# A change to a kernel

A Trainium2 kernel in raw Bass. Each change is traced through the code before it is run; then its result is given, and at the end why.

## The inputs

From the reference program:

~~~python
D_MODEL = 1024
BATCH = 1
SEQ = 2048
DEPTH = 1
DEC_BATCH = 8
DEC_SEQ = 4
PAST_LEN = 4096
PAGE_SIZE = 128
HEAD_DIM = 64
D_ATT = D_MODEL // 2
N_HEADS = D_ATT // HEAD_DIM
N_KV_HEADS = 2
IDX_HEADS = 4
IDX_DIM = 64
TOPK_MAX = 256
Q_BLOCK = 128
N_BUCKETS = 32
MAX_DISTANCE = 128
D_SSD = D_MODEL - D_ATT
SSD_HEAD_DIM = 64
SSD_HEADS = D_SSD // SSD_HEAD_DIM
SSD_GROUPS = 2
D_STATE = 64
CONV_W = 4
CONV_DIM = D_SSD + 2 * SSD_GROUPS * D_STATE
SSD_CHUNK = 128
N_EXPERT_GROUPS = 4
EXPERTS_PER_GROUP = 8
N_EXPERTS = N_EXPERT_GROUPS * EXPERTS_PER_GROUP
TOP_K_INNER = 2
D_EXPERT = D_MODEL // 2
ROW_BLOCK = 128
EPS = 1e-6
SPLIT_SIZES = (D_ATT, N_KV_HEADS * HEAD_DIM, N_KV_HEADS * HEAD_DIM, IDX_HEADS * IDX_DIM, IDX_DIM, IDX_HEADS, D_SSD, CONV_DIM, SSD_HEADS)
IN_DIM = D_ATT + 4 * N_KV_HEADS * HEAD_DIM // 2 + IDX_HEADS * IDX_DIM + IDX_DIM + IDX_HEADS + D_SSD + CONV_DIM + SSD_HEADS
kernel_name = 'hymba_dsa_ssd_hier_moe_step'
~~~

The reference program's inputs, by name, type and shape:

~~~text
x_prompt: float32 [1, 2048, 1024]
x_sample: float32 [8, 4, 1024]
cache_k: float32 [1, 320, 128, 2, 64]
cache_v: float32 [1, 320, 128, 2, 64]
cache_kidx: float32 [1, 320, 128, 64]
state_conv: float32 [1, 8, 3, 768]
state_ssm: float32 [1, 8, 8, 64, 64]
page_table: int32 [8, 32]
rel_bias: float32 [32, 8]
norm1_w: float32 [1, 1024]
w_in: float32 [1, 1024, 2380]
conv_w: float32 [1, 4, 768]
conv_b: float32 [1, 768]
dt_bias: float32 [1, 8]
a_log: float32 [1, 8]
d_skip: float32 [1, 8]
ssd_norm_w: float32 [1, 512]
w_out: float32 [1, 1024, 1024]
norm2_w: float32 [1, 1024]
w_router_group: float32 [1, 1024, 4]
b_router_group: float32 [1, 4]
w_router_expert: float32 [1, 1024, 32]
b_router_expert: float32 [1, 32]
w_gate: float32 [1, 32, 1024, 512]
w_up: float32 [1, 32, 1024, 512]
w_down: float32 [1, 32, 512, 1024]
norm_f_w: float32 [1024]
~~~

## The kernel

This version passes the check below. Parts that the changes do not touch are left out, as marked.

~~~python
from contextlib import ExitStack
import numpy as np
import concourse.bass as bass
from concourse import mybir
F32 = mybir.dt.float32
I32 = mybir.dt.int32
U32 = mybir.dt.uint32
BF16 = mybir.dt.bfloat16
ALU = mybir.AluOpType
ACT = mybir.ActivationFunctionType
AX = mybir.AxisListType
ds = bass.ds
P = 128
D = 1024
KD = D // P
SEQ = 2048
DEC_B, DEC_T = 8, 4
DEC = DEC_B * DEC_T
TOK = SEQ + DEC
TILES = SEQ // P
# ... lines 21 to 24 left out
HD = 64
HEADS, KVH, IDXH = 8, 2, 4
TOPK = 256
SSD_H, SSD_G, STATE = 8, 2, 64
CONV_DIM = 768
CT = CONV_DIM // P
XBC0, Z0, DT0 = 1604, 1092, 2372
IN_DIM = 2380
NEXP = 32
NGRP = 4
DE = 512
# ... lines 36 to 40 left out
GROUP = 4
GW = GROUP * P
NG = TILES // GROUP
BUCKETS = 32
BITS = 31
FREE = 2
# ... lines 47 to 55 left out
def constants():
# ... lines 57 to 95 left out
    cols, at = {}, 0
# ... lines 97 to 107 left out
class Alloc:
# ... lines 109 to 117 left out
    def sb(self, name, shape, dt=F32):
        return self.ctx.enter_context(self.nc.sbuf_tensor(f"{self.stage}_{name}", shape, dt))
    def ps(self, name, shape=(P, 512), dt=F32):
        return self.ctx.enter_context(self.nc.psum_tensor(f"{self.stage}_{name}", list(shape), dt))
    def sem(self, name):
        sem = self.nc.alloc_semaphore(name=f"{self.stage}_{name}")
        self.sems.append(sem)
        return sem
# ... lines 126 to 134 left out
def project(nc, io, keep):
    with Alloc(nc, "pj") as a:
        w = a.sb("w", [P, KD, IN_DIM])
        x = a.sb("x", [P, GROUP, D])
        junk = keep["xs"][:, 0:D]
        xT = a.sb("xT", [P, KD, GW])
        stage = a.sb("stage", [P, 2, GW])
# ... lines 142 to 148 stand in the diff
        n1 = a.sb("n1", [P, KD])
        cw = a.sb("cw", [P, CT, 5])
        ssq = a.sb("ssq", [P, GROUP])
        ms = a.sb("ms", [P, GROUP])
# ... lines 153 to 158 stand in the diff
        bits_i = a.sb("bits_i", [P, 2 * (BITS + 1)], I32)
        ub, xb, cand, took = (a.sb(n, [P, GROUP], I32) for n in ("ub", "xb", "cand", "took"))
# ... lines 161 to 163 left out
        rb, rb31 = a.sb("rb", [BUCKETS, HEADS]), a.sb("rb31", [BUCKETS, HEADS])
        rl = U[:, 0:IDXH * 512].rearrange("p (h n) -> p h n", h=IDXH)
        hits = [U[:, n * (MASKN // 2):(n + 1) * (MASKN // 2)].bitcast(BF16) for n in range(GROUP)]
        eq, cum = U[:, 0:MASKN], U[:, MASKN:2 * MASKN]
        vec = U[:, 0:HEADS * 384].rearrange("p (h c) -> p h c", c=384)
        rbb = sc[0:BUCKETS, 0:HEADS * P].rearrange("p (h c) -> p h c", c=P)
        tp = [a.ps(f"tp{n}") for n in range(2)]
        cm = [a.ps(f"cm{n}") for n in range(2)]
        rw = [a.ps(f"rw{n}") for n in range(2)]
# ... lines 173 to 194 stand in the diff
            at = sum(keys(h, j) for j in range(s))
            return sc[:, at:at + keys(h, s)]
        def blocks_before(h, s, kc):
            return GROUP * sum(range(1, h + 1)) + s * (h + 1) + kc
        def width(h, s, kc):
            return GW if kc < h else P * (s + 1)
# ... lines 201 to 205 left out
        def _(sp):
# ... lines 207 to 209 left out
            sp.dma_start(rb31[:], io["rel_bias"][BUCKETS - 1:BUCKETS, :].to_broadcast([BUCKETS, HEADS])).then_inc(par_in, 16)
# ... lines 211 to 213 left out
            for j in range(4):
                sp.dma_start(cw[:, :, j], io["conv_w"][0, j].rearrange("(m p) -> p m", p=P), allow_slow_non_contiguous=True).then_inc(bits_in, 16)
            sp.dma_start(cw[:, :, 4], io["conv_b"][0].rearrange("(m p) -> p m", p=P), allow_slow_non_contiguous=True).then_inc(bits_in, 16)
            sp.dma_start(bits_i[:], io["bitrow"]).then_inc(bits_in, 16)
            for k in range(KD):
                sp.dma_start(w[:, k, Z0:IN_DIM], io["w_in"][0, k * P:(k + 1) * P, Z0:IN_DIM]).then_inc(w_b, 16)
# ... lines 220 to 226 stand in the diff
                        sp.wait_ge(turned, 2 * (n - GROUP + 1))
                        sp.dma_start(x[:, s, :], xp[0, n * P:(n + 1) * P, :]).then_inc(x_in[s], 16)
                if g + 1 == NG:
                    sp.wait_ge(turned, 2 * NG * GROUP)
# ... lines 231 to 233 left out
                for m in range(4):
                    sp.wait_ge(cm_free, FREE + use_chunk(g, m) + 1)
                    sp.dma_start(io["qT"][m][:, t0:t0 + GW], stage[:, m % 2, :]).then_inc(st_out[m % 2], 16)
                if g + 1 == NG:
                    sp.wait_ge(cm_free, FREE + use_chunk(g, 6) + 1)
                    for m in range(2):
                        sp.dma_start(io["qiT"][m][:, t0:t0 + GW], qis[:, m, :]).then_inc(qi_st, 16)
                for m in range(CT):
                    sp.wait_ge(silud, CT * g + m + 1)
                    sp.dma_start(io["xactT"][m, :, t0:t0 + GW], act[:, m % 2, :]).then_inc(act_out[m % 2], 16)
                for s in range(GROUP):
                    n = g * GROUP + s
                    r0 = n * P
                    sp.wait_ge(rw_free, FREE + n + 1)
                    sp.dma_start(io["k_prompt"].rearrange("l b t g d -> (l b t) (g d)")[r0:r0 + P, :], rows[:, s, :]).then_inc(row_out_st[s], 16)
                    sp.dma_start(io["v_prompt"].rearrange("l b t g d -> (l b t) (g d)")[r0:r0 + P, :], keep["V"][:, n, :]).then_inc(row_out_st[s], 16)
# ... lines 250 to 255 stand in the diff
            sp.dma_start(io["v_sample"].rearrange("l b t g d -> (l b t) (g d)"), keep["V"][0:DEC, n, :]).then_inc(last_out, 16)
            sp.dma_start(io["kidx_sample"].rearrange("l b t d -> (l b t) d"), kid[0:DEC, 0, :]).then_inc(last_out, 16)
# ... lines 258 to 260 left out
            for b in range(DEC_B):
                sp.dma_start(io["conv_sample"][0, b], xtail[b * DEC_T + 1:(b + 1) * DEC_T, :]).then_inc(last_out, 16)
            sp.wait_ge(last_out, 16 * (4 + DEC_B))
            for i in range(2):
                sp.wait_ge(st_out[i], 16 * 2 * NG)
                sp.wait_ge(act_out[i], 16 * CT // 2 * NG)
                sp.wait_ge(z_out[i], 16 * 2 * NG)
# ... lines 268 to 295 stand in the diff
            v.memset(cnt[:], 0.0)
            v.memset(zero[:], 0.0)
# ... lines 298 to 300 left out
            v.tensor_copy(rbb, bc(rb[:].unsqueeze(2), [BUCKETS, HEADS, P])).then_inc(rb_ok, 1)
            v.sem_inc(xt_ready, FREE)
            v.sem_inc(rw_free, FREE)
# ... lines 304 to 313 stand in the diff
                        v.wait_ge(turned, 2 * (g * GROUP + s) + hf + 1)
                        v.tensor_tensor(xT[:, 4 * hf:4 * hf + 4, s * P:s * P + parts],
                                        tp[hf][:].rearrange("p (k t) -> p k t", t=P)[:, :, 0:parts],
                                        bc(n1[:, 4 * hf:4 * hf + 4].unsqueeze(2), [P, 4, parts]), ALU.mult).then_inc(xt_ready, 1)
            def taps(m, src, dst):
                v.tensor_scalar(dst, src(0), cw[:, m, 0:1], cw[:, m, 4:5], ALU.mult, ALU.add)
# ... lines 320 to 335 stand in the diff
                if n >= GROUP:
                    v.wait_ge(row_out_st[s], 48 * (n // GROUP))
                src = rw[s % 2]
                v.tensor_copy(rows[0:parts, s, :], src[0:parts, 0:128])
                v.tensor_copy(keep["V"][0:parts, n, :], src[0:parts, 128:256])
                v.tensor_copy(kid[0:parts, s, :], src[0:parts, 256:320])
                v.tensor_scalar(keep["widx"][0:parts, n, :], src[0:parts, 320:324], 0.0625, None, ALU.mult)
                v.tensor_copy(keep["dtr"][0:parts, n, :], src[0:parts, 324:332]).then_inc(rw_free, 1)
            def raw_out(n):
                v.wait_ge(raw_done, n + 1)
                dst = ctail if n < 2 else xtail
                rws = 3 if n < 2 else DEC
                v.tensor_copy(dst[:, (n % 2) * 384:(n % 2) * 384 + 384], zp[n % 2][0:rws, 0:384]).then_inc(raw_free, 1)
            def index_scores(h, s):
                row = row_of(h, s)
                for kc in range(h + 1):
                    wd = width(h, s, kc)
                    dst = row[:, GW * kc:GW * kc + wd]
                    v.drain()
                    if kc == h:
                        if s:
                            v.memset(dst[:, 0:P * s], 0.0)
                        v.tensor_scalar(dst[:, P * s:wd], keep["before"], LOW, None, ALU.mult)
# ... lines 359 to 365 stand in the diff
                            v.scalar_tensor_tensor(dst, rl[:, hd, 0:wd], weight, dst, ALU.mult, ALU.add).then_inc(sc_ok, 1)
            def count(h, tiles, op):
                for s in tiles:
                    v.tensor_scalar(hits[s][:, 0:keys(h, s)], row_of(h, s), cand[:, s:s + 1].bitcast(F32), None, op, ALU.add, accum_out=cnt[:, s:s + 1])
# ... lines 370 to 384 left out
            def steps(h, k0, k1):
                for k in range(k0, k1):
                    v.scalar_tensor_tensor(cand[:], ub[:], bits_i[:, k:k + 1], xb[:], ALU.bitwise_or, ALU.bitwise_xor)
                    v.drain().then_inc(cand_ok, 1)
                    count(h, by_vector(h), ALU.is_lt)
                    v.drain()
                    v.wait_ge(acnt_ok, BITS * h + k + 1)
                    v.tensor_tensor(took[:], cnt[:], lim[:], ALU.is_le)
                    v.drain()
                    shift = bits_i[:, BITS + 1 + k:BITS + 2 + k]
                    v.scalar_tensor_tensor(ub[:], took[:], shift, ub[:], ALU.logical_shift_left, ALU.bitwise_or)
                    v.drain()
            def masks(h):
                mine = slice(by_scalar(h)[0], GROUP)
                part = slice(0, GROUP - mine.start)
                v.tensor_tensor(cand[:], ub[:], xb[:], ALU.bitwise_xor)
                v.drain()
                count(h, by_scalar(h), ALU.is_gt)
                v.drain()
                v.tensor_scalar(took[:, mine], cnt[:, mine], float(TOPK), None, ALU.is_ge)
                v.tensor_scalar(lo16[:, part], ub[:, mine], 0xFFFF, None, ALU.bitwise_and)
                v.tensor_scalar(hi16[:, part], ub[:, mine], 16, None, ALU.logical_shift_right)
                v.drain()
                v.tensor_tensor(lo16[:, part], lo16[:, part], took[:, mine], ALU.add)
                v.drain()
                v.tensor_scalar(took[:, mine], lo16[:, part], 16, None, ALU.logical_shift_right)
                v.tensor_scalar(lo16[:, part], lo16[:, part], 0xFFFF, None, ALU.bitwise_and)
                v.drain()
                v.tensor_tensor(hi16[:, part], hi16[:, part], took[:, mine], ALU.add)
                v.drain()
                v.tensor_scalar(hi16[:, part], hi16[:, part], 16, None, ALU.logical_shift_left)
                v.drain()
                v.tensor_tensor(ub[:, mine], hi16[:, part], lo16[:, part], ALU.bitwise_or)
                v.drain()
                v.tensor_tensor(cand[:, mine], ub[:, mine], xb[:, mine], ALU.bitwise_xor)
                if h == 0:
                    v.memset(cand[:, 0:TOPK // P].bitcast(F32), -3.0e38)
                v.drain()
                count(h, range(GROUP), ALU.is_gt)
                v.tensor_scalar(low[:], cand[:].bitcast(F32), 0.5 * LOW, None, ALU.max)
                v.drain()
                v.tensor_scalar(need[:], cnt[:], -1.0, float(TOPK), ALU.mult, ALU.add)
                v.drain()
                for s in range(GROUP):
                    n = keys(h, s)
# ... lines 430 to 436 stand in the diff
                v.tensor_copy(vec[:, h, :], zp[h % 2][:, 0:384]).then_inc(vec_cp, 1)
            v.wait_ge(bits_in, 16 * 6)
            for g in range(NG):
                h = g - 1
                if g:
                    turned_out(g, P, GROUP)
                    if h:
                        v.wait_ge(mask_st, 16 * GROUP * h)
# ... lines 445 to 476 stand in the diff
                taps(m, lambda j: xw[:, m, :, j:j + DEC_T], keep["xactd"][:, m, :].rearrange("p (b t) -> p b t", t=DEC_T))
            row_out(NG * GROUP, 0, DEC)
            raw_out(2)
            raw_out(3)
            masks(NG - 2)
        @block.scalar
        def _(act_e):
            act_e.wait_ge(normed, 1)
            act_e.sem_inc(cm_free, FREE)
            act_e.sem_inc(z_free, FREE)
            def squares(g, parts, subs):
                for s in range(subs):
                    act_e.drain()
                    act_e.wait_ge(x_in[s], 16 * g + 16)
                    act_e.activation(junk[0:parts, :], x[0:parts, s, :], ACT.Square, accum_out=ssq[0:parts, s:s + 1]).then_inc(sq, 1)
            def evac(g, m):
                u = use_chunk(g, m)
                dec = g == NG
                width_ = DEC if dec else GW
                t0 = SEQ if dec else GW * g
                act_e.wait_ge(cm_done, u + 1)
                src = cm[u % 2][:, 0:width_]
                scale = 1.0
                if m < 4:
                    scale = HD ** -0.5
                    dst = keep["qTd"][:, m, :] if dec else stage[:, m % 2, :]
                    if not dec and 2 * g + m // 2:
                        act_e.wait_ge(st_out[m % 2], 16 * (2 * g + m // 2))
                elif m == 4:
                    dst = keep["kT"][:, t0:t0 + width_]
                elif m < 7:
                    dst = keep["qiTd"][:, m - 5, :] if dec else qis[:, m - 5, :]
                elif m == 7:
                    dst = keep["kiT"][:, t0:t0 + width_]
                elif dec:
                    dst = xdec[:, m - 8, :].rearrange("p (b j) -> p b j", j=7)[:, :, 3:7]
                    src = src.rearrange("p (b t) -> p b t", t=DEC_T)
# ... lines 514 to 524 stand in the diff
                act_e.wait_ge(z_done, n + 1)
# ... lines 526 to 540 stand in the diff
                    for s in by_scalar(h):
                        act_e.activation(hits[s][:, 0:keys(h, s)], row_of(h, s), ACT.Sign, bias=cand[:, s:s + 1].bitcast(F32),
                                         scale=-1.0, accum_out=cnt[:, s:s + 1])
                    act_e.drain().then_inc(acnt_ok, 1)
# ... lines 545 to 582 stand in the diff
            act_e.activation(keep["zd"][:], zp[0][0:DEC, :], ACT.Copy).then_inc(z_free, 1)
        @block.tensor
        def _(pe):
            pe.wait_ge(keep["const_in"], keep["const_n"])
            ident = keep["ident"]
            def turn(n, s, parts):
                pe.wait_ge(normed, n + 2)
                for hf in range(2):
                    pe.wait_ge(xt_ready, 2 * n + hf + 1)
                    for k in range(4):
                        mm = pe.transpose(tp[hf][:, k * P:k * P + parts], x[0:parts, s, (4 * hf + k) * P:(4 * hf + k + 1) * P],
                                          ident[0:parts, 0:parts])
                    mm.then_inc(turned, 1)
            def chan_cols(m):
                if m < 4:
                    return (HD * m, 256 + HD * m), HD
# ... lines 599 to 623 stand in the diff
                    for k in range(KD):
                        mm = pe.matmul(rw[s % 2][0:parts, o:o + c1 - c0], xT[:, k, s * P:s * P + parts], w[:, k, c0:c1],
                                       start=(k == 0), stop=(k == KD - 1))
                mm.then_inc(rw_done, 1)
                pe.wait_ge(z_free, n + 1)
# ... lines 629 to 636 left out
            pe.wait_ge(rb_ok, 1)
            for h in range(HEADS):
                if h >= 2:
                    pe.wait_ge(vec_cp, h - 1)
                pe.matmul(zp[h % 2][:, 0:384], rbb[:, h, :], keep["bucket_prompt"][0:BUCKETS, :], start=True, stop=True).then_inc(vec_ok, 1)
                if h == 1:
                    for s in range(GROUP):
                        turn(s, s, P)
            for g in range(NG):
                if g:
# ... lines 647 to 661 stand in the diff
            pe.wait_ge(z_free, FREE + n)
            raw_xbc(0, GW - 3, GW)
            raw_xbc(1, GW - 3, GW)
            pe.wait_ge(sc_in, 16)
            for m in range(CT):
                pe.wait_ge(raw_free, m + 1) if m < 2 else pe.wait_ge(st_copied, m - 1)
                pe.transpose(zp[m % 2][:, 0:3 * DEC_B], scst[:, m * P:(m + 1) * P], ident[0:3 * DEC_B, 0:3 * DEC_B]).then_inc(st_turned, 1)
            turn(n, 0, DEC)
            pe.wait_ge(xt_ready, 2 * n + 2 + FREE)
            for m in range(14):
                chunk(NG, m, DEC)
            pe.wait_ge(st_copied, CT)
            token_major(n, 0, DEC)
            pe.wait_ge(z_free, FREE + n + 1)
            raw_xbc(2, 0, DEC)
            raw_xbc(3, 0, DEC)
def ssd_prompt(nc, io, keep):
    with Alloc(nc, "sp") as a:
# ... lines 680 to 682 left out
        after = a.sb("after", [P, P])
# ... lines 684 to 703 left out
        xw = a.sb("xw", [P, SSD_H, HD])
# ... lines 705 to 711 left out
        rstd = a.sb("rstd", [P, 2])
        yo_sb = a.sb("yo_sb", [P, 2, 512])
        S = a.sb("S", [P, H2, HD])
# ... lines 715 to 719 left out
        turned, scaled, brow_ok, tri_ok, seg_ok, dec_ok, w_ok, yo_ok, yd_ok, st_ok, s_new, silu_ok, y_raw, sq_ok, ms_ok, pow_ok, y_ok, y_stored = (
            a.sem(n) for n in ("turned", "scaled", "brow_ok", "tri_ok", "seg_ok", "dec_ok", "w_ok", "yo_ok", "yd_ok", "st_ok",
                               "s_new", "silu_ok", "y_raw", "sq_ok", "ms_ok", "pow_ok", "y_ok", "y_stored"))
# ... lines 723 to 749 left out
        def _(pool):
# ... lines 751 to 756 left out
            def power(c):
                pool.wait_ge(ms_ok, c + 1)
                pool.tensor_tensor(rstd[:], ms[:], half[:], ALU.pow).then_inc(pow_ok, 1)
# ... lines 760 to 801 left out
        def _(v):
# ... lines 803 to 837 left out
            hd = [P, SSD_H, HD]
# ... lines 839 to 848 left out
            def chunk(j, b, more):
                c = 2 * j + b
                per = lambda t: bc(t[:, ds(c, 1), :].squeeze(1).unsqueeze(2), hd)
                v.wait_ge(brow_ok, c + 1)
                for n in range(2):
                    v.wait_ge(dec_ok, 2 * c + n + 1)
                    g3 = bc(pb[:, P + n * P:2 * P + n * P].unsqueeze(1), [P, 4, P])
                    v.tensor_tensor(dec[:, 4 * n:4 * n + 4, :], dec[:, 4 * n:4 * n + 4, :], g3, ALU.mult).then_inc(w_ok, 1)
                v.wait_ge(yo_ok, c + 1)
                v.tensor_tensor(y[:], pyo[:].rearrange("p (h d) -> p h d", d=HD), per(eacs), ALU.mult)
                for g in range(2):
                    gs = slice(HD * g, HD * g + HD)
                    v.tensor_tensor(S[gs], S[gs], bc(cdec[gs, ds(c, 1), H2 * g:H2 * g + H2].squeeze(1).unsqueeze(2), [HD, H2, HD]), ALU.mult)
                v.drain()
                v.tensor_tensor(y[:], y[:], xD[:], ALU.add)
                v.wait_ge(st_ok, c + 2)
                v.tensor_tensor(S[:], S[:], pst[:, 0:256].rearrange("p (h d) -> p h d", d=HD), ALU.add).then_inc(s_new, 1)
                v.drain()
                v.wait_ge(yd_ok, c + 2)
                v.tensor_tensor(y[:], y[:], pyd[:].rearrange("p (h d) -> p h d", d=HD), ALU.add)
                v.drain()
                v.wait_ge(silu_ok, c + 1)
                v.tensor_tensor(y[:], y[:], zc[:, b, :].rearrange("p (h d) -> p h d", d=HD), ALU.mult).then_inc(y_raw, 1)
                if more:
                    scale(c + 1)
                v.wait_ge(sq_ok, 2 * c + 2)
                v.tensor_scalar(ms[:], ssq[:], 1.0 / 256, EPS, ALU.mult, ALU.add).then_inc(ms_ok, 1)
                v.wait_ge(pow_ok, c + 1)
                v.wait_ge(y_stored, c + 1)
                for g in range(2):
                    ins = v.scalar_tensor_tensor(yo_sb[:, b, 256 * g:256 * g + 256], y[:, 4 * g:4 * g + 4, :].rearrange("p h d -> p (h d)"),
                                                 rstd[:, g:g + 1], normw[:, 256 * g:256 * g + 256], ALU.mult, ALU.mult)
                ins.then_inc(y_ok, 1)
                v.drain()
# ... lines 883 to 945 left out
def ssd_sample(nc, io, keep):
    with Alloc(nc, "sd") as a:
# ... lines 948 to 953 left out
        S = a.sb("S", [P, B8, 256])
# ... lines 955 to 963 left out
        xdt, xw, xD, y = (a.sb(n, [R, SSD_H, HD]) for n in ("xdt", "xw", "xD", "y"))
        junk, ssq, ms, rstd, yo = a.sb("junk", [R, 256]), a.sb("ssq", [R, 2]), a.sb("ms", [R, 2]), a.sb("rstd", [R, 2]), a.sb("yo", [R, 512])
# ... lines 966 to 1018 left out
        def _(v):
# ... lines 1020 to 1036 left out
            hd = [R, SSD_H, HD]
# ... lines 1038 to 1056 left out
            for n in range(4):
                ins = v.tensor_tensor(S[:, 2 * n:2 * n + 2, :], S[:, 2 * n:2 * n + 2, :], tb[n][:].rearrange("p (b q) -> p b q", q=256), ALU.add)
# ... lines 1059 to 1068 left out
            for g in range(2):
                ins = v.scalar_tensor_tensor(yo[:, 256 * g:256 * g + 256], y[:, 4 * g:4 * g + 4, :].rearrange("p h d -> p (h d)"),
# ... lines 1071 to 1123 left out
def score_sample(nc, io, keep):
    with Alloc(nc, "ss") as a:
        B, T, N = DEC_B, DEC_T, KEYS_DEC
# ... lines 1127 to 1131 left out
        KI = a.sb("KI", [HD, N])
# ... lines 1133 to 1141 left out
        TB = [a.ps(f"TB{n}") for n in range(2)]
# ... lines 1143 to 1179 left out
        def _(s):
            with s.Fori(0, B) as b:
                for n in range(4):
                    s.wait_ge(sm["t_ok"], 4 * b + n + 1)
                    dst = KI[0:HD, 1024 * n:1024 * n + 1024].rearrange("p (m q j k) -> p m j q k", m=2, q=P, j=2)[:, :, :, :, 0]
                    s.activation(dst, TB[n % 2][0:HD, :].rearrange("p (m j q) -> p m j q", m=2, j=2), ACT.Copy).then_inc(sm["t_free0"], 1)
        @block.vector
        def _(v):
            v.sem_inc(sm["t_free1"], 2)
            v.wait_ge(sm["par_in"], 16)
            for pg in range(4):
                q = slice(32 * pg, 32 * pg + 32)
                ins = v.tensor_scalar(idx[q], ptb[q].rearrange("p (b m g) -> p g b m", b=B, g=4)[:, pg], 32.0, keep["p_mod"][q, 1:2], ALU.mult, ALU.add)
# ... lines 1193 to 1195 left out
            def sequence(b, u):
                v.tensor_copy(wcur[:], wall[:, ds(b * T, T), :].rearrange("p t h -> p h t"))
                for h in range(IDXH):
                    hs = slice(HD * (h % 2), HD * (h % 2) + HD)
                    v.tensor_copy(qib[:, h, :], keep["qiTd"][hs, h // 2, ds(b * T, T)])
                v.tensor_copy(KI[0:HD, PAST:N], keep["kiT"][0:HD, ds(b * T + SEQ, T)]).then_inc(sm["q_ok"], 1)
                for n in range(4):
                    v.wait_ge(sm["t_ok"], 4 * b + n + 1)
                    dst = KI[0:HD, 1024 * n:1024 * n + 1024].rearrange("p (m q j k) -> p m j q k", m=2, q=P, j=2)[:, :, :, :, 1]
# ... lines 1205 to 1288 left out
def attend_prompt(nc, io, keep):
    with Alloc(nc, "ap") as a:
# ... lines 1291 to 1296 left out
        rl = a.sb("rl", [P, IDXH, 512])
# ... lines 1298 to 1300 left out
        PT = a.sb("PT", [P, 2, SEQ])
# ... lines 1302 to 1315 left out
        TB = [a.ps(f"TB{n}") for n in range(2)]
# ... lines 1317 to 1320 left out
        par_in, bias_in, relu_ok, sc_ok, pad_ok = (a.sem(n) for n in ("par_in", "bias_in", "relu_ok", "sc_ok", "pad_ok"))
# ... lines 1322 to 1330 left out
        def keys(s):
            return GW * H + P * (s + 1)
        def row_of(s):
            at = sum(keys(j) for j in range(s))
            return sc[:, at:at + keys(s)]
# ... lines 1336 to 1344 left out
        def blocks(i):
            n = P * (i + 1)
            return [(o, min(512, n - o)) for o in range(0, n, 512)]
        def index_block(n):
            s, kc = n // NG, n % NG
# ... lines 1350 to 1373 left out
        def _(sp):
# ... lines 1375 to 1380 left out
            def mask(i):
# ... lines 1382 to 1413 left out
        def _(s_):
            def positive(n):
                w = index_block(n)[2]
                for h in range(IDXH):
                    u = use_half(n, h // 2)
                    s_.wait_ge(s_ok, 2 * u + h % 2 + 1)
                    if n:
                        s_.wait_ge(sc_ok, IDXH * (n - 1) + h + 1)
                    s_.activation(rl[:, h, 0:w], SB[:, 2 * (u % 2) + h % 2, 0:w], ACT.Relu).then_inc(relu_ok, 1)
# ... lines 1423 to 1457 left out
        def _(v):
# ... lines 1459 to 1466 left out
            def index_scores(n):
                s, kc, w = index_block(n)
                dst = row_of(s)[:, GW * kc:GW * kc + w]
# ... lines 1470 to 1472 left out
                    v.tensor_scalar(dst[:, P * s:w], keep["before"], LOW, None, ALU.mult)
# ... lines 1474 to 1564 left out
            def pair(i, c):
                u = PAIRS * i + c
                mask, near = mask_of(i), near_of(i)
# ... lines 1568 to 1619 left out
        def _(pe):
# ... lines 1621 to 1624 left out
            def index_half(n, half):
                s, kc, w = index_block(n)
                use = use_half(n, half)
                free(use)
                for h in (2 * half, 2 * half + 1):
                    hs = slice(HD * (h % 2), HD * (h % 2) + HD)
# ... lines 1631 to 1690 left out
def attend_sample(nc, io, keep):
    with Alloc(nc, "as") as a:
        B, T, N = DEC_B, DEC_T, KEYS_DEC
# ... lines 1694 to 1703 left out
        PT = a.sb("PT", [P, MG * 4 + 1, R])
# ... lines 1705 to 1716 left out
        TB = [a.ps(f"TB{n}") for n in range(2)]
# ... lines 1718 to 1928 left out
        ssq, ms, rstd, gsum, ngm, ex, s1 = (a.sb(n, [P, 1]) for n in ("ssq", "ms", "rstd", "gsum", "ngm", "ex", "s1"))
# ... lines 1930 to 2148 left out
            v.tensor_copy(keep["blocks"][0:1, 1:NEXP + 1], incl[0:1, :])
# ... lines 2150 to 2210 left out
        wd = [keep["ew_d"], a.sb("wd", [P, DE // P, D])]
# ... lines 2212 to 2221 left out
        tp, pgu, ph, py = a.ps("tp"), a.ps("pgu"), a.ps("ph"), a.ps("py")
# ... lines 2223 to 2329 left out
            pe.sem_inc(sm["turned"], 1)
# ... lines 2331 to 2384 left out
        ssq, ms, rstd = (a.sb(n, [P, 1]) for n in ("ssq", "ms", "rstd"))
# ... lines 2386 to 2469 left out
def trunk_step(nc, io, stages=99):
# ... lines 2471 to 2474 left out
    io["blocks"] = nc.dram_tensor("blocks", (1, NEXP + 1), I32).ap()
    with Alloc(nc, "keep") as a:
        keep = {
            "const": a.sb("const", [P, CONST.shape[1]]),
            "kT": a.sb("kT", [P, TOK]), "kiT": a.sb("kiT", [P, TOK]), "V": a.sb("V", [P, TILES + 1, P]),
            "widx": a.sb("widx", [P, TILES + 1, IDXH]), "dtr": a.sb("dtr", [P, TILES + 1, SSD_H]),
            "xactd": a.sb("xactd", [P, CT, DEC]), "qTd": a.sb("qTd", [P, 4, DEC]), "qiTd": a.sb("qiTd", [P, 2, DEC]),
            "zd": a.sb("zd", [DEC, 512]), "dt": a.sb("dt", [P, TILES + 1, SSD_H]), "dA": a.sb("dA", [P, TILES + 1, SSD_H]),
# ... lines 2483 to 2524 left out
    io, arrays = {}, {}
# ... lines 2526 to 2528 left out
        io[name] = nc.dram_tensor(f"in_{name}", arr.shape, _mybir.dt.from_np(arr.dtype), kind="ExternalInput").ap()
    for name, arr in (("const", CONST), ("keyrow", KEYROW), ("bitrow", BITROW)):
        arrays[f"in_{name}"] = arr
        io[name] = nc.dram_tensor(f"in_{name}", arr.shape, _mybir.dt.from_np(arr.dtype), kind="ExternalInput").ap()
    for name, shape in OUTPUTS:
        io[name] = nc.dram_tensor(f"out_{name}", shape, _mybir.dt.float32, kind="ExternalOutput").ap()
# ... lines 2535 to 2537 left out
~~~

## The check

Each version is built for the chip and then run in the instruction-level simulator with its race detector on. The run must end, and the outputs must be finite and agree with the reference within bounds. A version can fail by a data race, a semaphore race, a deadlock, NaN or inf, wrong values, a read of memory that it has not written, or a refusal by the build. The simulator fills memory that was never written with NaN and refuses most reads of bytes that still belong to an earlier tile.

## Change 1, to the kernel above

~~~diff
--- before.py
+++ after.py
@@ -142,7 +142,6 @@
         qis = a.sb("qis", [P, 2, GW])
         xst = a.sb("xst", [P, 2, 3 + GW])
         halo = a.sb("halo", [P, CT, 3])
-        xdec = a.sb("xdec", [P, CT, 7 * DEC_B])
         act = a.sb("act", [P, 2, GW])
         rows = a.sb("rows", [P, GROUP, P])
         zst = a.sb("zst", [P, 2, 512])
@@ -153,6 +152,8 @@
         rstd = a.sb("rstd", [P, GROUP])
         half = a.sb("half", [P, GROUP])
         kid = a.sb("kid", [P, GROUP, HD])
+        tap = a.sb("tap", [P, GW])
+        xdec = tap[:, 0:CT * 7 * DEC_B].rearrange("p (m n) -> p m n", m=CT)
         xtail, ctail, scst = x[0:DEC, 2, 0:CONV_DIM], x[0:3, 1, 0:CONV_DIM], x[0:3 * DEC_B, 3, 0:CONV_DIM]
         sc = a.sb("sc", [P, MASKW])
         U = a.sb("U", [P, 2 * MASKN])
@@ -173,22 +174,29 @@
         zp = [a.ps(f"zp{n}") for n in range(2)]
         w_a, w_b, par_in, sc_in, bits_in = (a.sem(n) for n in ("w_a", "w_b", "par_in", "sc_in", "bits_in"))
         x_in = [a.sem(f"x_in{s}") for s in range(GROUP)]
-        names = ("sq", "mean", "powd", "normed", "turned", "xt_ready", "cm_done", "cm_free", "conved", "silud", "rw_done", "rw_free",
+        names = ("sq", "mean", "powd", "normed", "turned", "xt_ready", "cm_done", "cm_free", "conved_v", "conved_p", "silud", "rw_done", "rw_free",
                  "z_done", "z_free", "st_turned", "st_copied", "raw_done", "raw_free", "last_out", "qi_st")
-        (sq, mean, powd, normed, turned, xt_ready, cm_done, cm_free, conved, silud, rw_done, rw_free,
+        (sq, mean, powd, normed, turned, xt_ready, cm_done, cm_free, conved_v, conved_p, silud, rw_done, rw_free,
          z_done, z_free, st_turned, st_copied, raw_done, raw_free, last_out, qi_st) = (a.sem(n) for n in names)
         st_out, act_out, z_out = ([a.sem(f"{n}{i}") for i in range(2)] for n in ("st_out", "act_out", "z_out"))
         row_out_st = [a.sem(f"row_st{s}") for s in range(GROUP)]
-        rb_ok, vec_ok, vec_cp, skew_w = (a.sem(n) for n in ("rb_ok", "vec_ok", "vec_cp", "skew_w"))
+        rb_ok, vec_ok, vec_cp, skew_w, idx_ok, relu_ok = (a.sem(n) for n in ("rb_ok", "vec_ok", "vec_cp", "skew_w", "idx_ok", "relu_ok"))
         sc_ok, cand_ok, acnt_ok, mask_ok, mask_st = (a.sem(n) for n in ("sc_ok", "cand_ok", "acnt_ok", "mask_ok", "mask_st"))
         block = a.block()
         xp, xs = io["x_prompt"], io["x_sample"]
-        def first_use(g):
-            return sum(14 + 4 * GROUP * j for j in range(g))
         def use_chunk(g, m):
-            return first_use(g) + m + 4 * g * min(m, GROUP) if g < NG else first_use(NG) + m
-        def use_head(g, s, kc, h):
-            return first_use(g) + s + 1 + 4 * (g * s + kc) + h
+            return 14 * g + m
+        BESIDE = {1: [0, 0] + [3] * 10 + [1, 0], 2: [0] * 4 + [2] * 10, 3: [0] * 6 + [2, 1] * 4}
+        ROWS = {1: [0, 0, 0, 0], 2: [4, 4, 3, 0], 3: [3, 3, 3, 3]}
+        def steps_beside(g, m):
+            at = sum(BESIDE[g][0:m])
+            return at, at + BESIDE[g][m]
+        def steps_rows(g, s):
+            at = sum(BESIDE[g]) + sum(ROWS[g][0:s])
+            return at, at + ROWS[g][s]
+        def blocks_beside(g, m):
+            every = [(s, kc) for s in range(GROUP) for kc in range(g)]
+            return every[2 * m:2 * m + 2]
         def keys(h, s):
             return GW * h + P * (s + 1)
         def row_of(h, s):
@@ -220,7 +228,13 @@
             sp.wait_ge(vec_cp, HEADS)
             for h in range(HEADS):
                 sp.dma_start(io["skew"][h].rearrange("(q c) -> q c", c=384), vec[:, h, :]).then_inc(skew_w, 16)
+            def store_masks(h):
+                for s in range(GROUP):
+                    sp.wait_ge(mask_ok, GROUP * h + s + 1)
+                    sp.dma_start(io["mask"][GROUP * h + s][:, 0:keys(h, s)], row_of(h, s)).then_inc(mask_st, 16)
             for g in range(NG):
+                if g == 3:
+                    store_masks(1)
                 for s in range(GROUP):
                     n = (g + 1) * GROUP + s
                     if g + 1 < NG:
@@ -250,6 +264,8 @@
                     sp.dma_start(io["kidx_prompt"].rearrange("l b t d -> (l b t) d")[r0:r0 + P, :], kid[:, s, :]).then_inc(row_out_st[s], 16)
                     sp.wait_ge(z_free, FREE + n + 1)
                     sp.dma_start(io["z"][r0:r0 + P, :], zst[:, s % 2, :]).then_inc(z_out[s % 2], 16)
+                if g == 1:
+                    store_masks(0)
             n = NG * GROUP
             sp.wait_ge(rw_free, FREE + n + 1)
             sp.dma_start(io["k_sample"].rearrange("l b t g d -> (l b t) (g d)"), rows[0:DEC, 0, :]).then_inc(last_out, 16)
@@ -268,28 +284,46 @@
             for s in range(GROUP):
                 sp.wait_ge(row_out_st[s], 48 * NG)
             sp.wait_ge(qi_st, 32)
-            sp.wait_ge(skew_w, 16 * HEADS)
+            store_masks(2)
+            sp.wait_ge(mask_st, 16 * GROUP * (NG - 1))
         @block.gpsimd
         def _(pool):
             pool.memset(half[:], -0.5)
             pool.memset(halo[:], 0.0).then_inc(powd, 1)
             pool.wait_ge(powd, 1)
-            def power(g, parts):
+            def normalise(g, parts, subs):
                 pool.wait_ge(mean, g + 1)
                 pool.tensor_tensor(rstd[0:parts, :], ms[0:parts, :], half[0:parts, :], ALU.pow).then_inc(powd, 1)
-            def store_masks(h):
-                for s in range(GROUP):
-                    pool.wait_ge(mask_ok, GROUP * h + s + 1)
-                    pool.dma_start(io["mask"][GROUP * h + s][:, 0:keys(h, s)], row_of(h, s)).then_inc(mask_st, 16)
-            power(0, P)
-            power(1, P)
-            power(2, P)
-            store_masks(0)
-            power(3, P)
-            store_masks(1)
-            power(NG, DEC)
-            store_masks(2)
-            pool.wait_ge(mask_st, 16 * GROUP * (NG - 1))
+                pool.wait_ge(powd, g + 2)
+                for s in range(subs):
+                    pool.tensor_scalar(x[0:parts, s, :], x[0:parts, s, :], rstd[0:parts, s:s + 1], None, ALU.mult).then_inc(normed, 1)
+            def conv(g, m):
+                n = CT // 2 * g + m // 2
+                here, dst = xst[:, m % 2, :], act[:, m % 2, :]
+                if n:
+                    pool.wait_ge(conved_p, n)
+                pool.tensor_copy(here[:, 0:3], halo[:, m, :])
+                pool.wait_ge(cm_free, FREE + use_chunk(g, 8 + m) + 1)
+                pool.drain()
+                pool.tensor_copy(halo[:, m, :], here[:, GW:GW + 3])
+                if n:
+                    pool.wait_ge(act_out[m % 2], 16 * n)
+                pool.tensor_scalar(dst, here[:, 0:GW], cw[:, m, 0:1], cw[:, m, 4:5], ALU.mult, ALU.add)
+                for j in range(1, 4):
+                    pool.tensor_scalar(tap[:], here[:, j:j + GW], cw[:, m, j:j + 1], None, ALU.mult)
+                    pool.drain()
+                    ins = pool.tensor_tensor(dst, dst, tap[:], ALU.add)
+                    if j < 3:
+                        pool.drain()
+                ins.then_inc(conved_p, 1)
+            normalise(0, P, GROUP)
+            pool.wait_ge(bits_in, 16 * 6)
+            for g in range(NG):
+                for m in range(1, CT, 2):
+                    conv(g, m)
+                if g + 1 < NG:
+                    normalise(g + 1, P, GROUP)
+            normalise(NG, DEC, 1)
         @block.vector
         def _(v):
             v.memset(ssq[:], 0.0).then_inc(normed, 1)
@@ -304,10 +338,6 @@
             def means(g, parts, n):
                 v.wait_ge(sq, n)
                 v.tensor_scalar(ms[0:parts, :], ssq[0:parts, :], 1.0 / D, EPS, ALU.mult, ALU.add).then_inc(mean, 1)
-            def normalise(g, parts, subs):
-                v.wait_ge(powd, g + 2)
-                for s in range(subs):
-                    v.tensor_scalar(x[0:parts, s, :], x[0:parts, s, :], rstd[0:parts, s:s + 1], None, ALU.mult).then_inc(normed, 1)
             def turned_out(g, parts, subs):
                 for s in range(subs):
                     for hf in range(2):
@@ -320,16 +350,16 @@
                 for j in range(1, 4):
                     v.drain()
                     ins = v.scalar_tensor_tensor(dst, src(j), cw[:, m, j:j + 1], dst, ALU.mult, ALU.add)
-                ins.then_inc(conved, 1)
+                ins.then_inc(conved_v, 1)
             def conv(g, m):
-                q = CT * g + m
+                n = CT // 2 * g + m // 2
                 here = xst[:, m % 2, :]
                 v.tensor_copy(here[:, 0:3], halo[:, m, :])
                 v.wait_ge(cm_free, FREE + use_chunk(g, 8 + m) + 1)
                 v.drain()
                 v.tensor_copy(halo[:, m, :], here[:, GW:GW + 3])
-                if q >= 2:
-                    v.wait_ge(act_out[m % 2], 16 * (q // 2))
+                if n:
+                    v.wait_ge(act_out[m % 2], 16 * n)
                 taps(m, lambda j: here[:, j:j + GW], act[:, m % 2, :])
             def row_out(n, s, parts):
                 v.wait_ge(rw_done, n + 1)
@@ -359,7 +389,7 @@
                     for hd in range(IDXH):
                         weight = keep["widx"][:, GROUP * h + s, hd:hd + 1]
                         v.drain()
-                        v.wait_ge(cm_free, FREE + use_head(h + 1, s, kc, hd) + 1)
+                        v.wait_ge(relu_ok, IDXH * blocks_before(h, s, kc) + hd + 1)
                         if kc < h and hd == 0:
                             v.tensor_scalar(dst, rl[:, hd, 0:wd], weight, None, ALU.mult).then_inc(sc_ok, 1)
                         else:
@@ -430,7 +460,6 @@
                     drop_mask(v, row_of(h, s), cand[:, s:s + 1].bitcast(F32), need[:, s:s + 1], low[:, s:s + 1],
                               eq[:, 0:n], cum[:, 0:n], bc(zero[:], [P, n])).then_inc(mask_ok, 1)
             means(0, P, GROUP)
-            normalise(0, P, GROUP)
             turned_out(0, P, GROUP)
             for h in range(HEADS):
                 v.wait_ge(vec_ok, h + 1)
@@ -445,32 +474,32 @@
                     for s in range(GROUP):
                         index_scores(h, s)
                     sign(h)
-                    steps(h, 0, 8)
-                for m in range(CT):
-                    conv(g, m)
+                for m in range(14):
                     if g:
-                        steps(h, 8 + m, 9 + m)
+                        steps(h, *steps_beside(g, m))
+                    if m in (9, 11, 13):
+                        conv(g, m - 9)
                 if g + 1 < NG:
                     means(g + 1, P, (g + 2) * GROUP)
                 for s in range(GROUP):
+                    if g == 1 and s == 0:
+                        masks(h)
                     row_out(g * GROUP + s, s, P)
-                    if s == 0 and g + 1 < NG:
-                        normalise(g + 1, P, GROUP)
                     if g:
-                        steps(h, 14 + 3 * s, 17 + 3 * s)
-                if 0 < g < NG - 1:
-                    steps(h, 26, BITS)
+                        steps(h, *steps_rows(g, s))
+                if g == 2:
                     masks(h)
             raw_out(0)
             raw_out(1)
-            xw = xdec[:].rearrange("p m (b j) -> p m b j", j=7)
+            xw = xdec.rearrange("p m (b j) -> p m b j", j=7)
             for m in range(CT):
                 v.wait_ge(st_turned, m + 1)
                 v.tensor_copy(xw[:, m, :, 0:3], zp[m % 2][:, 0:24].rearrange("p (b j) -> p b j", j=3)).then_inc(st_copied, 1)
             means(NG, DEC, NG * GROUP + 1)
-            normalise(NG, DEC, 1)
+            last = sum(BESIDE[NG - 1]) + sum(ROWS[NG - 1])
+            steps(NG - 2, last, last + 2)
             turned_out(NG, DEC, 1)
-            steps(NG - 2, 26, BITS)
+            steps(NG - 2, last + 2, BITS)
             for m in range(CT):
                 v.wait_ge(cm_free, FREE + use_chunk(NG, 8 + m) + 1)
                 v.drain()
@@ -514,11 +543,14 @@
                 else:
                     q = CT * g + m - 8
                     if q >= 2:
-                        act_e.wait_ge(conved, q - 1)
+                        act_e.wait_ge(conved_p if m % 2 else conved_v, q // 2)
                     dst = xst[:, m % 2, 3:3 + GW]
                 act_e.activation(dst, src, ACT.Copy, scale=scale).then_inc(cm_free, 1)
             def silu(g, m):
-                act_e.wait_ge(conved, CT * g + m + 1)
+                if g == NG:
+                    act_e.wait_ge(conved_v, CT // 2 * NG + m + 1)
+                else:
+                    act_e.wait_ge(conved_p if m % 2 else conved_v, CT // 2 * g + m // 2 + 1)
                 buf = keep["xactd"][:, m, :] if g == NG else act[:, m % 2, :]
                 act_e.activation(buf, buf, ACT.Silu).then_inc(silud, 1)
             def z_copy(n, s):
@@ -526,15 +558,14 @@
                 if n >= 2:
                     act_e.wait_ge(z_out[s % 2], 16 * (n // 2))
                 act_e.activation(zst[:, s % 2, :], zp[s % 2][:], ACT.Copy).then_inc(z_free, 1)
-            def positive(h, s):
-                for kc in range(h + 1):
-                    for hd in range(IDXH):
-                        u = use_head(h + 1, s, kc, hd)
-                        act_e.wait_ge(cm_done, u + 1)
-                        done = IDXH * blocks_before(h, s, kc) + hd + 1
-                        if done > IDXH:
-                            act_e.wait_ge(sc_ok, done - IDXH)
-                        act_e.activation(rl[:, hd, 0:width(h, s, kc)], cm[u % 2][:, 0:width(h, s, kc)], ACT.Relu).then_inc(cm_free, 1)
+            def positive(h, s, kc):
+                b = blocks_before(h, s, kc)
+                for hd in range(IDXH):
+                    act_e.wait_ge(idx_ok, IDXH * b + hd + 1)
+                    if b:
+                        act_e.wait_ge(sc_ok, IDXH * (b - 1) + hd + 1)
+                    bank = (rw if hd < 2 else zp)[hd % 2]
+                    act_e.activation(rl[:, hd, 0:width(h, s, kc)], bank[:, 0:width(h, s, kc)], ACT.Relu).then_inc(relu_ok, 1)
             def steps(h, k0, k1):
                 for k in range(k0, k1):
                     act_e.wait_ge(cand_ok, BITS * h + k + 1)
@@ -545,38 +576,38 @@
             squares(0, P, GROUP)
             for g in range(NG):
                 h = g - 1
-                for m in range(8):
+                if g == 1:
+                    act_e.wait_ge(skew_w, 16 * HEADS)
+                if h > 0:
+                    act_e.wait_ge(mask_ok, GROUP * h)
+                for m in range(14):
+                    blocks = blocks_beside(g, m)
+                    for s, kc in blocks[0:1]:
+                        positive(h, s, kc)
                     evac(g, m)
-                    if g and m < GROUP:
-                        if g == 1 and m == 0:
-                            act_e.wait_ge(skew_w, 16 * HEADS)
-                        if h and m == 0:
-                            act_e.wait_ge(mask_ok, GROUP * h)
-                        positive(h, m)
-                    if g and m >= 4:
-                        steps(h, 2 * m - 8, 2 * m - 6)
-                for m in range(CT):
-                    evac(g, 8 + m)
-                    if m:
-                        silu(g, m - 1)
+                    for s, kc in blocks[1:2]:
+                        positive(h, s, kc)
+                    if m >= 10:
+                        silu(g, m - 10)
                     if g:
-                        steps(h, 8 + m, 9 + m)
+                        steps(h, *steps_beside(g, m))
+                silu(g, CT - 2)
                 silu(g, CT - 1)
                 if g + 1 < NG:
                     squares(g + 1, P, GROUP)
                 for s in range(GROUP):
                     z_copy(g * GROUP + s, s)
                     if g:
-                        steps(h, 14 + 3 * s, 17 + 3 * s)
-                if 0 < g < NG - 1:
-                    steps(h, 26, BITS)
+                        steps(h, *steps_rows(g, s))
             squares(NG, DEC, 1)
+            last = sum(BESIDE[NG - 1]) + sum(ROWS[NG - 1])
+            steps(NG - 2, last, last + 2)
             for m in range(8):
                 evac(NG, m)
             act_e.wait_ge(st_copied, CT)
-            steps(NG - 2, 26, BITS)
             for m in range(CT):
                 evac(NG, 8 + m)
+            steps(NG - 2, last + 2, BITS)
             for m in range(CT):
                 silu(NG, m)
             act_e.wait_ge(z_done, NG * GROUP + 1)
@@ -599,25 +630,28 @@
                 if m == 7:
                     return (1024, 1024), HD
                 return ({4: 512, 5: 768, 6: 768 + P}.get(m, XBC0 + (m - 8) * P),), P
-            def chunk(g, m, width_):
+            def chunk(g, m, width_, k0=0, k1=KD):
                 u = use_chunk(g, m)
                 starts, cols = chan_cols(m)
-                pe.wait_ge(cm_free, u + 1)
-                for k in range(KD):
+                if k0 == 0:
+                    pe.wait_ge(cm_free, u + 1)
+                for k in range(k0, k1):
                     for n, c0 in enumerate(starts):
                         mm = pe.matmul(cm[u % 2][cols * n:cols * n + cols, 0:width_], w[:, k, c0:c0 + cols], xT[:, k, 0:width_],
                                        start=(k == 0), stop=(k == KD - 1))
-                mm.then_inc(cm_done, 1)
-            def index_products(h, s):
-                for kc in range(h + 1):
-                    wd = width(h, s, kc)
-                    for h0 in (0, 2):
-                        u = use_head(h + 1, s, kc, h0)
-                        pe.wait_ge(cm_free, u + 2)
-                        for hd in (h0, h0 + 1):
-                            hs = slice(HD * (hd % 2), HD * (hd % 2) + HD)
-                            pe.matmul(cm[(u + hd - h0) % 2][:, 0:wd], qis[hs, hd // 2, P * s:P * s + P], keep["kiT"][hs, GW * kc:GW * kc + wd],
-                                      start=True, stop=True).then_inc(cm_done, 1)
+                if k1 == KD:
+                    mm.then_inc(cm_done, 1)
+            def index_products(h, s, kc):
+                wd = width(h, s, kc)
+                b = blocks_before(h, s, kc)
+                for h0 in (0, 2):
+                    if b:
+                        pe.wait_ge(relu_ok, IDXH * (b - 1) + h0 + 2)
+                    for hd in (h0, h0 + 1):
+                        hs = slice(HD * (hd % 2), HD * (hd % 2) + HD)
+                        bank = (rw if hd < 2 else zp)[hd % 2]
+                        pe.matmul(bank[:, 0:wd], qis[hs, hd // 2, P * s:P * s + P], keep["kiT"][hs, GW * kc:GW * kc + wd],
+                                  start=True, stop=True).then_inc(idx_ok, 1)
             def token_major(n, s, parts):
                 pe.wait_ge(rw_free, n + 1)
                 for c0, c1, o in ((512, 768, 0), (1024, Z0, 256), (DT0, IN_DIM, 324)):
@@ -647,15 +681,24 @@
                     for s in range(GROUP):
                         turn(g * GROUP + s, s, P)
                 pe.wait_ge(xt_ready, (g + 1) * (2 * GROUP) + FREE)
+                if g:
+                    pe.wait_ge(rw_free, FREE + GROUP * g)
+                    pe.wait_ge(z_free, FREE + GROUP * g)
                 for m in range(14):
                     if g == 0 and m == 0:
                         pe.wait_ge(w_a, 16 * KD)
                     if g == 0 and m == 8:
                         pe.wait_ge(w_b, 16 * KD)
-                        pe.wait_ge(vec_cp, HEADS)
-                    chunk(g, m, GW)
-                    if g and m < GROUP:
-                        index_products(g - 1, m)
+                    blocks = blocks_beside(g, m)
+                    chunk(g, m, GW, 0, KD // 2)
+                    for s, kc in blocks[0:1]:
+                        index_products(g - 1, s, kc)
+                    chunk(g, m, GW, KD // 2, KD)
+                    for s, kc in blocks[1:2]:
+                        index_products(g - 1, s, kc)
+                pe.wait_ge(vec_cp, HEADS)
+                if g:
+                    pe.wait_ge(relu_ok, IDXH * blocks_before(g, 0, 0))
                 for s in range(GROUP):
                     token_major(g * GROUP + s, s, P)
             n = NG * GROUP
~~~

### Trace

1. The hunks, in order.
 - `xdec` (336 floats) loses its own tensor. `tap` [P, 512] is new and `xdec` becomes a view of it.
 - `conved` splits into `conved_v` and `conved_p`; `idx_ok` and `relu_ok` are new. `use_chunk` becomes `14*g+m`. `BESIDE`, `ROWS` and `blocks_beside` are new.
 - SP takes over `store_masks` (h=0 after g=1, h=1 at the start of g=3, h=2 at the end). The final `skew_w` wait is replaced.
 - Pool gets `normalise` and the odd convolutions (`xst`, `act` half 1, `halo`, `tap`). Vector loses them.
 - Vector and ACT: the search steps are respread and `masks(0)` moves. The relu handshake goes to `relu_ok`.
 - ACT: `positive` works per block and reads `rw`/`zp`. It is interleaved with `evac`.
 - PE: `chunk` is split into k halves with `index_products` between and after them, in banks `rw0, rw1, zp0, zp1`. The `vec_cp` wait moves and waits on `rw_free`, `z_free` and `relu_ok` are added.

2. `tap`/`xdec`: 6*56 = 336 floats fit in 512. Net growth is 2048-1344 = 704 bytes per partition; the total cannot be formed from the printed lines. Can Vector write `xdec` while Pool still reads `tap`? Pool's last use is `conv(3, 5)`, which brings `conved_p` to 12. ACT's `silu(3,5)` waits for 9+2+1 = 12, and `z_copy(15)` comes later on ACT. PE's `wait_ge(z_free, FREE + n)` precedes the raw products that Vector waits on before its `xw` copy. Closed.

3. Pool `normalise`: `powd` is 1 after the memsets and g+2 after each power, so `pool.wait_ge(powd, g + 2)` is exact. `normed` now has two incrementing engines. Could Pool meet ACT's wait for 1? Pool needs `mean`, which needs `sq`, which comes from ACT after that very wait. PE's `n + 2` needs Vector's one plus n+1 from Pool. x is read by the squares first, through `sq` and `mean`. Vector's first `halo` read is ordered after Pool's memset through `normed` and `turned`.

4. Pool `conv`: `cw` is covered by `bits_in` 96. In g=0, m=1, n=0: `here[:,0:3]`, `cm_free`, a drain, the halo copy, tap 0 to `dst`. Then for each j `tap` is written, drained, added, and drained for j<3. The last add carries `conved_p`, and the next conv begins with `pool.wait_ge(conved_p, n)`, so overwriting `tap` and `here` is ordered. The operands are fp32 SBUF, with no PSUM operand. The `act_out[1]` thresholds are 16*(3g+m//2), one store per use.

5. `conved` on ACT: chunk 10 (q=2) waits `conved_v` 1 and chunk 11 (q=3) waits `conved_p` 1. At g=3, chunk 13 gives q=23 and waits for 11. These equal the number of earlier uses of that half. Deadlock? Vector runs `conv(g,0)` after the steps of m=9, and ACT has done those before `evac` of m=10. Conv 2 sits at m=11, before ACT's m=12. The silus run 0..3 at m=10..13, then 4 and 5. Nothing circular appears.

6. Step counts: `BESIDE[1]` sums to 31, `BESIDE[2]` to 20 plus rows 11 = 31, and `BESIDE[3]` to 12 plus rows 12 = 24, then 26, then 31. Both engines use the same tables. The masks follow step 31 each time. `mask_st`: Vector at g=2 needs 64, supplied after SP's g=1; at g=3 it needs 128, supplied at the head of SP's g=3, whose `mask_ok` 8 comes from Vector's g=2. No cycle.

7. Index banks: at g=1 PE waits `rw_free` and `z_free` 2+4, so the four banks were read out. b=0 uses them fresh. b=1 waits `relu_ok` 2, then 4. Before the row products PE waits 16, 48 and 96 at g=1, 2 and 3; `blocks_before(g,0,0)` is 4, 12 and 24. The two heads of a pair use different 64-row halves but different banks. `vec_cp` 8 precedes the first row products in `zp`. Accumulation in `cm` is in another bank, so the split group keeps its bits.

8. `rl` overwrites: `positive` with b>0 waits `sc_ok` 4(b-1)+hd+1, the previous reader. The first use over `vec` waits `skew_w` 128, which also replaces SP's dropped wait. At g=2 and 3 `mask_ok` 4 and 8 cover `eq`/`cum`.

9. `qis` is one buffer per group: the products at g read group g-1's values, and `evac(g, 5)` and `evac(g, 6)` overwrite them. Are all products issued before the chunk 5 that releases the overwrite?
 - g=1: 4 blocks, at m=0 and 1. g=2: 8 blocks, at m=0..3. In both, PE issues them before chunk 5, so `cm_done` of chunk 5 implies they are complete.
 - g=3: 12 blocks, `every[2 * m:2 * m + 2]`, so m=5 carries blocks 10 (s=3, kc=1) and 11 (s=3, kc=2).

10. PE at g=3, m=5: `chunk(..., 0, KD // 2)`, block 10, `chunk(..., KD // 2, KD)` with `mm.then_inc(cm_done, 1)`, then block 11. Chunk index u = 42+5 = 47, so `cm_done` becomes 48 before block 11 runs.
 ACT at m=5: `positive` of block 10, then `evac(3, 5)`, whose only wait is `act_e.wait_ge(cm_done, u + 1)` = 48. It writes `qis[:, 0, 0:512]`.
 Block 11, heads 0 and 1, reads `qis[hs, 0, 384:512]`. Its wait is `relu_ok` 4*22+2 = 90, met by block 10's relus.

11. Does anything hold ACT until block 11 is read? `positive` of block 11 waits `idx_ok`, but it stands after `evac(3, 5)` in ACT's stream. The branch `elif m < 7` has no wait of its own. Nothing holds PE until the overwrite is over either. The read and the write are therefore unordered on every schedule. Heads 2 and 3 read `qis[:, 1]`, which `evac(3, 6)` overwrites only after chunk 6, issued after block 11. `kiT` is clear: kc reaches 2 (columns below 1536) and `evac(3, 7)` writes from 1536.

12. Earlier phases close by steps 2 to 8. The one fault is the write-after-read on `qis[:, 0]` at g=3, m=5. PE's block 11 and ACT's `evac(3, 5)` both follow `cm_done` 48 with no edge between them. The forecast is that the race detector reports it before any wrong index score could be compared.

Verdict before the run: it fails with a data race (chance of passing: 4 in 100).

### Result

The version failed with a data race.

~~~text
RaceCondition: Single-core race (core 0)
WRITE(pj_qis) without proper synchronization with prior op READ(pj_qis) which is PE instruction #1149, but this WRITE is only synchronized with PE instructions through #1148.
Prior Instruction I-4857 :  PE Matmult wait:S[pj_relu_ok]>=90 out=[dt.float32@pj_rw0_set:[[512, 128], [1, 512]]] in=[dt.float32@keep_kiT_set+1024:[[2080, 64], [1, 512]], dt.float32@pj_qis_set+384:[[1024, 64], [1, 128]]] start_tensor_calc=True stop_tensor_calc=True tile_size=(64, 128) tile_position=(0, 0)  update:S[pj_idx_ok]++1
Current Instruction I-3288 : ACT Activation wait:S[pj_cm_done]>=48 out=[dt.float32@pj_qis_set:[[1024, 128], [1, 512]]] in=[dt.float32@pj_cm1_set:[[512, 128], [1, 512]], 0, 1, 0] func=ActivationFunctionType.Copy  update:S[pj_cm_free]++1
~~~

## Trying a fix

Steps 9 to 11 already found this fault. The READ, PE #1149 waiting for `pj_relu_ok` 90, is block 11's head 0 on `pj_qis_set+384`; the WRITE, I-3288 waiting for `pj_cm_done` 48, is `evac(3, 5)`. A repair can make the `qis` evacuation wait on `idx_ok` for all the group's products.

~~~diff
--- before.py
+++ after.py
@@ -536,4 +536,6 @@
                 elif m < 7:
                     dst = keep["qiTd"][:, m - 5, :] if dec else qis[:, m - 5, :]
+                    if g and not dec:
+                        act_e.wait_ge(idx_ok, IDXH * blocks_before(g, 0, 0))
                 elif m == 7:
                     dst = keep["kiT"][:, t0:t0 + width_]
~~~

The new waits are for 16, 48 and 96, every index product through the current group, so both `qis` halves are free before overwriting. At g=3, PE's last block needs `relu_ok` 90 and 92, both supplied by block 10 before `evac(3, 5)`, so no cycle arises. No buffer or increment is added. The remaining risk is a second fault behind the first, in the Pool convolutions, the left-out lines or the space total. Chance of passing: 86 in 100.

The patched version passed the check.

The pass confirms the cause and bears out the forecast's counts, in the simulator; the patched version was not run on a chip. The patch cures the fault. It asks slightly more than needed: `evac(3, 5)` needs `idx_ok` 94, not 96, and no run tested the waits at m=6 or g<3 alone. It gives up the overlap of that evacuation with block 11. Running `positive` for block 11 before `evac(3, 5)` could also serve.

## Why change 1 failed

A write must be synchronised with every prior read of its bytes by another engine, and of the incrementing engine's own work a count covers only what it did up to the increment. The rule comes from the race message. Before the change `index_products` stood only after chunks 0 to 3, so in each group every PE read of `qis` was issued before chunk 5, and the wait on `cm_done` was enough.

A chip is exposed too: the Trainium skill's architecture overview calls unsynchronised access by independent engines to one memory a real hazard. Whether values would change was not run.

The trace in hindsight. The trace's forecast was right, and steps 9 to 11 decided it. The head 0 read is the pair printed; the head 1 read of the same columns is inferred from the code. The failing run settles the `qis` doubt directly. The pass of the patched version supports the closures on `tap`, `conved_p`, `relu_ok` and the search steps, within the simulator. Step 2 left the space total open because lines are left out; the patched version adds no buffer and passed, so the space suffices.

To carry over. When reads of a single buffer are interleaved with the producer chunks that will refill it, check in every group, and first in the one with the most reads, that each read is issued before the increment that releases the refill, or that the refill waits for a count which that read has to reach first. Include reads placed just after that increment in the same slot.
